# A change to a kernel

A Trainium2 kernel in raw Bass. Each change is traced through the code before it is run; then its result is given, and at the end why.

## The inputs

From the reference program:

~~~python
D_MODEL = 1024
BATCH = 1
SEQ = 256
DEPTH = 2
EPS = 1e-6
M_HEADS = 4
M_DH = D_MODEL // 8
M_W = M_HEADS * M_DH
M_CHUNK = 128
CONV_K = 4
B_HEADS = 8
B_DH = D_MODEL // 16
B_W = B_HEADS * B_DH
MOBA_BLOCK = 256
MOBA_TOPK = 3
MOBA_QCHUNK = 64
C_HEADS = 8
C_DH = D_MODEL // 16
C_VDH = 2 * C_DH
C_W = C_HEADS * C_VDH
C_QBLOCK = 128
PEER_HEADS = 8
PEER_NKEYS = 128
PEER_N = PEER_NKEYS * PEER_NKEYS
PEER_DK = 256
PEER_TOPK = 16
PEER_TOK_CHUNK = 128
IN_EVEN = 4 * M_W + 2 * M_HEADS + 3 * B_W
MIX_EVEN = M_W + B_W
IN_ODD = 4 * C_HEADS * C_DH + C_HEADS * C_VDH
N_EVEN = (DEPTH + 1) // 2
N_ODD = DEPTH // 2
DEPTH_2 = 1
HEAD_DIM = 64
MEM_LEN = 256
GRID_W = 64
NA_HEADS = D_MODEL // (2 * HEAD_DIM)
NA_WIN_ROWS = 8
NA_WIN_COLS = 16
DIL_PAIRS = ((128, 1), (512, 4), (2048, 16))
DIL_GROUPS = len(DIL_PAIRS)
DIL_HEADS_PER_GROUP = D_MODEL // (4 * HEAD_DIM)
DIL_HEADS = DIL_GROUPS * DIL_HEADS_PER_GROUP
DIL_BLOCK = 128
MEM_HEADS = 4
T5_BUCKETS = 32
T5_MAX_DIST = 1024
def setup_inputs(seed=0):
    out = dict(first_inputs(seed))
    for name, value in second_inputs(seed + 1).items():
        if name != "x":
            out[name + "_2"] = value
    return out
def setup_inputs(seed=0):
    import zlib
    import numpy as np
    out = dict(_drawn_inputs(seed))
    spreads = {}
    factors = {'norm_mix_g': 2.987,
     'ev_igate_b': 8.0,
     'ev_mnorm_g': 2.896,
     'ev_qn_g': 3.937,
     'ev_kn_g': 5.23,
     'od_qn_g': 4.071,
     'od_kn_g': 3.066,
     'g_mix_2': 2.908,
     'qk_gain_2': 3.791,
     't5_table_2': 3.173,
     'g_mem_2': 8.0,
     'b_r1_2': 50.44,
     'b_r2_2': 27.112,
     'od_onorm_g': 3.363,
     'na_rpb_2': 5.596,
     'g_ffn_2': 8.0}
    for name, (base, spread) in spreads.items():
        noise = np.random.default_rng([zlib.crc32(name.encode()), seed]).standard_normal(out[name].shape)
        drawn = base * np.exp(spread * noise) if base else spread * noise
        out[name] = jnp.asarray(drawn.astype(out[name].dtype))
    for name, factor in factors.items():
        out[name] = (out[name] * factor).astype(out[name].dtype)
    return out
~~~

## The kernel

This version passes the check below. Parts that the changes do not touch are left out, as marked.

~~~python
import math
from contextlib import ExitStack
import numpy as np
import concourse.bass as bass
from concourse import mybir
F32 = mybir.dt.float32
U32 = mybir.dt.uint32
ALU = mybir.AluOpType
ACT = mybir.ActivationFunctionType
AX = mybir.AxisListType
P = 128
HALF = P // 2
D = 1024
S = 256
T = S // P
KT = D // P
EPS = 1e-6
NEG = -1e30
RING = 4
CH = 512
# ... lines 21 to 27 left out
PEER_H, NKEYS, TOPK = 8, 128, 16
# ... lines 29 to 31 left out
PICKS = 2 * UNITS * TOPK
ROWS = 8
DIAGS = 8
IN1, OUT1, WQ1 = 12, 4, 8
PARTS = IN1 + OUT1 + WQ1
# ... lines 37 to 43 stand in the diff
FULL = CAP
PIECES = 12
C_ID, C_DIST, C_MASKT, C_NAM, C_BLK, C_IOTA = 0, 128, 512, 768, 832, 960
C_SEL = C_IOTA + P
C_N = C_SEL + 1
# ... lines 49 to 60 left out
def shape_constants():
# ... lines 62 to 65 left out
    c[:, C_DIST:C_DIST + 3 * P] = np.where(dist >= 0, dist, -NEG)
# ... lines 67 to 85 left out
    for g, (win, dil) in enumerate(DIL_PAIRS):
        dmask[:, g] = np.where((rel % dil == 0) & (n <= win // 2), 0, NEG)
    return c, onehot, dmask
def weight_stream():
# ... lines 90 to 92 left out
    for n in (2, 3, 0, 1):
        slots.append(("ada", view("ada_w", 0, n * CH), [("part", n), ("quarters", n)]))
    vecs = [("vec", view("ada_w", l, n * CH), [("sum" if l == 0 or n >= 10 else "row", l, n)])
            for l in range(2) for n in range(12) if l or n >= 4]
    for i in MIX_VECS:
        vecs[i] = ("mix", vecs[i][1], [("part", vecs[i][2][0][2]), ("fold", *vecs[i][2][0][1:])])
    def rows(name, w, c0, dst):
# ... lines 100 to 142 left out
def attention_segments(stage, v):
# ... lines 144 to 147 left out
    def unit(chunk, base, parts):
        u = len(units)
        units.append(dict(chunk=chunk, base=base, n=len(parts), first=len(segs)))
        for i, (qt, kt, b, bias, val) in enumerate(parts):
# ... lines 152 to 160 left out
def last_segments(v):
# ... lines 162 to 168 left out
    for h in range(NA_HEADS):
        bias = [na_bias[:, h, (2 - 2 * t) * GRID_W:(2 - 2 * t) * GRID_W + S] for t in range(T)]
        home = (flat_y, flat_h)[h // 4][:, h % 4 * CH:(h % 4 + 1) * CH]
        seg(h, 0, 4, h, bias, (zn, 64 * h), home, 0, [stat[:, 2 * h + t:2 * h + t + 1] for t in range(T)])
    wide = [spare[:, 0:3 * CH], spare[:, 3 * CH:6 * CH], flat_y[:, 0:3 * CH], flat_h[:, 0:3 * CH]]
    for pair in range(2):
        for g in range(DIL_GROUPS):
            for h in (2 * pair, 2 * pair + 1):
# ... lines 177 to 179 left out
                seg(NA_HEADS + h, 8, 14, i, bias, (zn, 512 + 64 * i), wide[h][:, g * CH:(g + 1) * CH], free,
                    [stat[:, 16 + 6 * h + 3 * t + g:17 + 6 * h + 3 * t + g] for t in range(T)], g == 0, g == DIL_GROUPS - 1)
    for h in range(MEM_HEADS):
        home = (flat_y[:, 3 * CH:4 * CH], flat_h[:, 3 * CH:4 * CH], work[:, 0:CH], work[:, CH:2 * CH])[h]
# ... lines 184 to 186 left out
def program(nc, a, out):
    ctx = ExitStack()
    with ctx:
        ctx.enter_context(nc.allow_non_contiguous_dma(reason="small parameter columns"))
        def sb(name, shape, dt=F32):
            return ctx.enter_context(nc.sbuf_tensor(name, shape, dt))
        def sem(name):
            return ctx.enter_context(nc.semaphore(name))
        x = sb("x", [P, T, D])
        h = sb("h", [P, T, D])
        y_g2 = sb("y_g2", [P, 4 * D])
        y = y_g2[:, 0:T * D].rearrange("p (t n) -> p t n", t=T)
        g2 = y_g2[:, T * D:4 * D].rearrange("p (l n) -> p l n", l=2)
        hT = sb("hT", [P, KT, S])
        mod = sb("mod", [P, 5 * D])
        arena = sb("arena", [P, 32768])
        ring = arena[:, 0:RING * KT * CH].rearrange("p (r n) -> p r n", r=RING)
        zbuf = arena[:, 16384:24576]
        tk = arena[:, 24576:30720]
# ... lines 206 to 212 stand in the diff
        convw = cst[:, C_CONV:C_CONV + 32].rearrange("p (c n) -> p c n", c=8)
        gate_w = cst[:, C_GATE:C_GATE + 64].rearrange("p (k c) -> p k c", k=KT)
        gw36 = cst[:, C_ROUTE:C_ROUTE + 288].rearrange("p (k c) -> p k c", k=KT)
        ada_rows = sb("ada_rows", [P, 3, CH])
        small = sb("small", [P, 64])
        nmax = sb("nmax", [P, 8])
        den = sb("den", [P, 8])
        eps = sb("eps", [P, 1])
        ones1 = sb("ones1", [P, 1])
        rbias = cst[:, C_GATE:C_GATE + 36]
        modc = cst[:, C_GATE + 48:C_GATE + 64]
        lam_rows = sb("lam_rows", [P, 4, 64])
        onorm_t = sb("onorm", [P, P])
        onorm = onorm_t[:, :]
        ident = cst[:, C_ID:C_ID + P]
        quarter = cst[:, C_SEL:C_SEL + 1]
        flat_h = h[:, :, :].rearrange("p t n -> p (t n)")
        mix_part = [flat_h[:, CH:2 * CH], flat_h[:, 3 * CH:4 * CH]]
        ada_part = [work[:, 0:CH], work[:, CH:2 * CH]]
        dist = cst[:, C_DIST:C_DIST + 3 * P]
        maskT = cst[:, C_MASKT:C_MASKT + S]
        na_mask = cst[:, C_NAM:C_NAM + GRID_W]
        blk = cst[:, C_BLK:C_BLK + P]
        iota_cap = cst[:, C_IOTA:C_IOTA + CAP]
        iota = cst[:, C_IOTA:C_IOTA + TOPK]
        memv = ada_rows[:, 0, :].rearrange("p (t n) -> p t n", t=T)
        mem_rows = [y[:, 0, :], h[:, 0, :]]
        rowbuf = [arena[:, 2048 * b:2048 * (b + 1)] for b in ROW_HOMES]
        ring1 = [mod[:, 0:2048], tk[:, 4096:6144]]
        ring2 = [work[:, :], ring1[1]]
        zq = zbuf[:, 0:1024].rearrange("p (h n) -> p h n", h=C_HEADS)
        zk = zbuf[:, 1024:3072].rearrange("p (h n) -> p h n", h=C_HEADS)
        zv = zbuf[:, 3072:5120].rearrange("p (t n) -> p t n", t=T)
        zt1 = zbuf[:, 5120:5632].rearrange("p (b c n) -> p b c n", b=2, c=2)
        squares = [work[:, 512 * b:512 * (b + 1)] for b in range(2)]
        soft = [[work[:, 0:512], work[:, 512:1024], h[:, t, 0:512], h[:, t, 512:1024]] for t in range(T)]
        softT = [work[:, 1536:2048], zbuf[:, 5632:6144]]
        root64 = work[:, 1024:1536]
        na_bias = mod[:, 2048:5120].rearrange("p (h j) -> p h j", h=NA_HEADS)
        dil_bias = tk[:, 0:12 * 384].rearrange("p (i j) -> p i j", i=12)
        def zt(c):
            b, c = (zbuf, c) if c < 16 else (mod, c - 16)
            return b[:, c * S:(c + 1) * S]
        def zt2(c):
            b, c = (zbuf, c) if c < 16 else (mod, c - 16)
            return b[:, c * S:(c + 2) * S]
        def chunks(c, n):
            b, c = (zbuf, c) if c < 16 else (mod, c - 16)
            return b[:, c * S:(c + n) * S].rearrange("p (c n) -> p c n", c=n)
        zn = zbuf[:, 4096:4096 + T * 1536].rearrange("p (t n) -> p t n", t=T)
        gp = ctx.enter_context(nc.psum_tensor("gp", [P, 2, 512], F32))
        sp_ = ctx.enter_context(nc.psum_tensor("scores", [P, 2, 512], F32))
# ... lines 265 to 270 left out
        loaded = sem("loaded")
        c_ready = sem("c_ready")
        w_landed = [sem(f"w_landed{i}") for i in range(RING)]
# ... lines 274 to 298 left out
        x_ready = sem("x_ready")
# ... lines 300 to 377 left out
        r_mm = sem("r_mm")
# ... lines 379 to 381 left out
        p_in = [sem(f"p_in{i}") for i in range(AHEAD)]
        p_used = sem("p_used")
        e_up = sem("e_up")
        e_act = sem("e_act")
        e_sig = sem("e_sig")
        e_down = sem("e_down")
# ... lines 388 to 393 stand in the diff
        sel_ready = sem("sel_ready")
        gath_done = sem("gath_done")
        selt_done = sem("selt_done")
        selt_moved = sem("selt_moved")
# ... lines 398 to 407 left out
        for n, (name, _, _) in enumerate(slots):
# ... lines 409 to 412 left out
        place, before, use, taken, held = [], [], [], {}, [0] * RING
        for n, (name, _, _) in enumerate(slots):
            kind = name if name == "ada" else "vec" if name in ("vec", "mix") else "last" if name in ("in2", "out2") else "query" if name == "wq0" else "lead"
            order = turns_of[kind]
            r = order[taken.get(kind, 0) % len(order)]
            taken[kind] = taken.get(kind, 0) + 1
# ... lines 419 to 423 left out
        for m, n in enumerate(phase_slots["in0"]):
# ... lines 425 to 435 left out
        order += [(n, t) for t in range(T) for n in phase_slots["out2"]]
        group_of = {grp: g for g, grp in enumerate(order)}
# ... lines 438 to 492 left out
        def last_bank(i):
            return (sp_ if i < 8 or i // 2 % 2 else gp)[:, i % 2, :]
# ... lines 495 to 497 left out
        def norm_bank(stage_name, b):
            return op[:, 1, :] if stage_name == "moba" else (sp_[:, 0, :], sp_[:, 1, :], op[:, 0, :])[b]
# ... lines 500 to 511 left out
        picks = zbuf[:, 6144:8192]
# ... lines 513 to 534 left out
        EXP_ROWS = [{row + 2: u for row, (u, stage) in rows.items() if stage == 4} for rows in PICK_ROWS]
# ... lines 536 to 543 left out
        ml_rows = tk[0:4, 3072:3072 + 9 * S].rearrange("p (r n) -> p r n", r=9)
        I_, F_, A_, E_, B_, G_, NM_, EM_, ONE_ = (ml_rows[:, i, :] for i in range(9))
        ml_cols = small[:, 0:16].rearrange("p (c t h) -> p c t h", c=2, t=T)
        t5_hot = tk[0:T5_BUCKETS, 5376:5376 + TW]
        t5_mask = flat_y[0:DIL_HPG, 0:3 * TW]
# ... lines 549 to 554 stand in the diff
        route = zbuf[:, 6400:6400 + 256]
        route_u = zbuf[:, 6656:6688].bitcast(U32)
        hot0 = zbuf[:, 6688:6704].rearrange("p (t n) -> p t n", t=T)
        hot1 = zbuf[:, 6704:6720].rearrange("p (t n) -> p t n", t=T)
        picked_in = zbuf[:, 6720:6784].rearrange("p (t n) -> p t n", t=T)
        w_in = zbuf[:, 7064:7128].rearrange("p (t n) -> p t n", t=T)
        picked = zbuf[:, 6800:6864].rearrange("p (t n) -> p t n", t=T)
        rank = zbuf[:, 6864:6928].rearrange("p (t n) -> p t n", t=T)
        w_over = zbuf[:, 6928:6992].rearrange("p (t n) -> p t n", t=T)
        below = zbuf[:, 6992:7056].rearrange("p (t n) -> p t n", t=T)
        over = zbuf[:, 7056:7058]
        flag = zbuf[:, 7058:7059].bitcast(U32)
        all_ones = gvec[:, 0:P]
        earlier = gvec[:, P:2 * P]
        xe = mod[:, 0:1024].rearrange("p (k n) -> p k n", k=KT)
        eout = mod[:, 1024:2048]
        selT = mod[:, 2048:2304].rearrange("p (t n) -> p t n", t=T)
        sel = mod[:, 2304:2560].rearrange("p (t n) -> p t n", t=T)
        selg = mod[:, 2560:2816].rearrange("p (t n) -> p t n", t=T)
        hid = mod[:, 2816:3328].rearrange("p (f n) -> p f n", f=4)
        hid_rows = mod[:, 3328:3840]
# ... lines 576 to 579 left out
        def spill_view(s, j):
            return moe_slot[s].rearrange("p (k c) -> p k c", k=KT if j < 2 else 4)
        def spill_src(j, e):
            v = w_e[j].rearrange("e (k p) n -> p e k n", p=P)
            if isinstance(e, int):
                return v[:, e, :, :]
            return v[:, bass.ds(e, 1), :, :].rearrange("p o k n -> p (o k) n")
        def piece_place(q, n):
            if isinstance(q, int) and q == 0 and n < AHEAD:
                return n
# ... lines 590 to 599 stand in the diff
            return a["moe_pieces"][bass.ds(q, 1), n, :, :].rearrange("o p n -> p (o n)")
# ... lines 601 to 607 stand in the diff
                    slot_free(sync, before[n])
                sync.dma_start(ring[:, place[n], :], a["w_slots"][n]).then_inc(w_landed[place[n]], 16)
            for n in range(phase_slots["in2"][0]):
                load_weights(n)
            sync.wait_ge(h_ready, T)
            sync.wait_ge(y_ready, 1)
            for q in range(q_of(T, 2)):
                if q == WQ1:
                    sync.wait_ge(sub_done, 4 + PEER_H)
                    sync.dma_start(keys, a["peer_keys"][1].rearrange("c n d -> n c d")).then_inc(loaded, 16)
# ... lines 618 to 621 left out
            sync.wait_ge(x_ready, T + 5)
            for t in range(T):
                sync.dma_start(mem_rows[t], a["mem_2"][0][t * P:(t + 1) * P, :]).then_inc(loaded, 16)
# ... lines 625 to 628 left out
            for n in range(phase_slots["in2"][0], phase_slots["in2"][0] + RING):
                sync.wait_ge(vsum, rows_left(place[n]))
                sync.dma_start(ring[:, place[n], :], a["w_slots"][n]).then_inc(w_landed[place[n]], 16)
            for n in range(phase_slots["in2"][0] + RING, len(slots)):
                load_weights(n)
            def first_piece(n):
                sync.dma_start(moe_slot[n], piece_src(0, n)).then_inc(p_in[n], 16)
            def next_piece(q, n):
                r = piece_place(q, n)
                sync.dma_start(moe_slot[r], piece_src(q, n)).then_inc(p_in[r], 16)
            for n in range(2):
# ... lines 640 to 653 stand in the diff
            for n in range(PIECES):
                sync.wait_ge(p_used, PIECES + n - (AHEAD if n < AHEAD - MOE_RING else MOE_RING) + 1)
                next_piece(1, n)
            with sync.Fori(2, QUADS) as q:
                for n in range(PIECES):
                    sync.wait_ge(p_used, q * PIECES + (n - MOE_RING + 1))
                    next_piece(q, n)
            for n in range(4):
                sync.wait_ge(scat_read, 4 * (QUADS - 1) + 2 * n + 2)
# ... lines 663 to 665 left out
            with sync.If(sync.value_load(flag[0:1, 0:1], min_val=0, max_val=2 * S) > 0):
                sync.wait_ge(p_used, PIECES * QUADS)
                for s in range(MOE_RING):
                    e, j = divmod(s, 3)
                    sync.dma_start(spill_view(s, j), spill_src(j, e)).then_inc(p_in[s], 16)
                with sync.Fori(1, N_EXP // 2) as i:
                    for s in range(MOE_RING):
# ... lines 673 to 677 left out
                        sync.dma_start(spill_view(s, j), spill_src(j, i * 2 + e)).then_inc(p_in[s], 16)
                sync.wait_ge(x_ready, 6 * T + 1)
# ... lines 680 to 684 left out
        def _(pool):
# ... lines 686 to 690 left out
            def load_gain(n, src):
                if n >= 1:
                    pool.wait_ge(gvec_used, T * n)
                row = bass.AP(tensor=src.tensor, offset=src.offset, ap=[[0, P], [1, D]])
                pool.dma_start(gvec[:], row).then_inc(gvec_in, 16)
            def gate_and_square():
                pool.wait_ge(sig_done, 1)
                pool.wait_ge(lam_in, 48)
                pool.tensor_tensor(mo_sig, mo_sig, mnorm.unsqueeze(1).to_broadcast([P, T, CH]), ALU.mult).then_inc(sig_done, 1)
                pool.wait_ge(mm_read, M_HEADS)
                for t in range(T):
                    pool.tensor_tensor(h[:, t, 0:CH], y[:, t, 0:CH], y[:, t, 0:CH], ALU.mult).then_inc(hn_sq, 1)
            def divide_causal():
                for j in range(len(causal)):
                    pool.wait_ge(d_inv, j + 1)
                    for t in range(T):
                        rows = causal_logits(j, t)
                        k = 2 * (j % 4) + t
                        ins = pool.tensor_tensor(rows, rows, den[:, k:k + 1].to_broadcast([P, (t + 1) * P]), ALU.mult)
                    ins.then_inc(scale_ready, 1)
            def divide_last():
                for sg in last_segs:
                    u = sg["u"]
                    pool.wait_ge(d_inv, U0 + u + 1)
                    rows = sg["home"].rearrange("p (t n) -> p t n", t=T)
                    inv = den_last[:, 2 * u:2 * u + 2].unsqueeze(2).to_broadcast([P, T, S])
                    pool.tensor_tensor(rows, rows, inv, ALU.mult).then_inc(scale_ready, 1)
# ... lines 718 to 737 left out
            pool.dma_start(lam_rows[:], bass.AP(tensor=a["od_lam"].tensor, offset=0, ap=[[0, P], [64, 4], [1, 64]])).then_inc(lam_in, 16)
# ... lines 739 to 763 left out
            pool.wait_ge(x_ready, 4 * T + 1)
# ... lines 765 to 776 left out
        def _(pe):
            def project(name, part=slice(None), tile=None):
                for n in phase_slots[name][part]:
# ... lines 780 to 783 left out
                    for j, grp in enumerate(groups):
# ... lines 785 to 789 left out
                        bank = gp[:, g % 2, :]
                        if grp[0] == "part":
# ... lines 792 to 796 left out
                        elif grp[0] == "fold":
# ... lines 798 to 801 left out
                            mm = pe.matmul(bank[r:r + 1, :], ident[0:24, 12 * l + m:12 * l + m + 1], ada_b[:, :], start=False, stop=True)
                        elif grp[0] == "quarters":
# ... lines 804 to 806 left out
                            mm = pe.matmul(bank, ident[0:24, m:m + 1].to_broadcast([24, P]), ada_b[:, :], start=False, stop=True)
# ... lines 808 to 815 left out
                        elif grp[0] == "rows":
# ... lines 817 to 831 left out
                                mm = pe.matmul(bank[:, 0:S], hT[:, k, P:S], w[:, k, grp[1]:grp[1] + S],
                                               start=k == 0, stop=k == KT - 1)
                        else:
                            for c in range(2):
                                for k in range(KT):
# ... lines 837 to 846 stand in the diff
                    turn_rows(src[:, t, :], halves)
            def turn_rows(rows, halves=2):
                for b in range(halves):
                    n = turned[0]
                    if n >= 2:
                        pe.wait_ge(turn_moved, n - 1)
                    for c in range(4):
                        k = 4 * b + c
                        mm = pe.transpose(tp[:, n % 2, c * P:(c + 1) * P], rows[:, k * P:(k + 1) * P], ident)
# ... lines 856 to 861 left out
            def turn_normed(t, normed):
                for b in range(2):
# ... lines 864 to 866 left out
                    for c in range(4):
                        k = 4 * b + c
                        mm = pe.transpose(tp[:, n % 2, c * P:(c + 1) * P], h[:, t, k * P:(k + 1) * P], ident)
# ... lines 870 to 882 left out
            def head_spread(stage_name, i):
# ... lines 884 to 888 left out
                for half in range(2):
                    r = 32 * j + 16 * half
                    mm = pe.matmul(tp[64 * half:64 * (half + 1), i % 2, :], ident[:, r:r + 1].to_broadcast([P, 64]),
# ... lines 892 to 930 left out
            def last_values(p):
                for i in (2 * p, 2 * p + 1):
# ... lines 933 to 937 left out
                    for c in range(T):
                        rows, c0 = sg["v"]
# ... lines 940 to 1009 left out
            def causal_values(p):
                for j in (2 * p, 2 * p + 1):
# ... lines 1012 to 1014 left out
                    rows, c0 = causal[j]["v"]
# ... lines 1016 to 1077 left out
            def mlstm():
                pe.wait_ge(silu_done, 8)
                pe.wait_ge(gates_c, 1)
                def scores(hh):
# ... lines 1082 to 1088 left out
                    pe.matmul(sp_[:, hh % 2, S:S + P], k[:, P:S], q[:, P:S], start=True, stop=True).then_inc(mm_s, 1)
# ... lines 1090 to 1115 left out
            def turn_keys(l):
                if l == 0:
                    pe.wait_ge(keys_in, 16)
                else:
                    pe.wait_ge(loaded, 16 * (NLOADS + 1))
# ... lines 1121 to 1195 left out
            def part(t, p):
# ... lines 1197 to 1212 left out
            def sum_squares(t, j):
                pe.wait_ge(d_sq, 4 * t + j + 1)
                pe.matmul(sp_[32 * j:32 * (j + 1), 0, :], blk[:, 48:80], squares[j % 2], start=True, stop=True).then_inc(d_sqsum, 1)
# ... lines 1216 to 1342 left out
            pe.wait_ge(loaded, 16 * NLOADS)
# ... lines 1344 to 1376 left out
            for m in range(RING):
# ... lines 1378 to 1390 left out
            keep_clock("wq0", 6)
# ... lines 1392 to 1396 left out
            project("out2", tile=0)
            project("out2", slice(0, 1), tile=1)
            turn_normed(0, 4 * T + 1)
            project("out2", slice(1, 2), tile=1)
            hT_ready()
            route_tile(0)
# ... lines 1403 to 1412 stand in the diff
                    for b in range(2):
                        if not (isinstance(i, int) and e2 == 0):
                            pe.wait_ge(e_act, i * 4 + (2 * e2 + b - 1))
                        bank = (sp_ if j == 0 else gp)[:, b, :]
# ... lines 1417 to 1422 left out
                pe.wait_ge(p_in[s0 + 2], i * 16 + (loop[s0 + 2] + 16))
                w = moe_slot[s0 + 2].rearrange("p (k c) -> p k c", k=4)
                pe.wait_ge(e_act, i * 4 + (2 * e2 + 2))
                for t in range(T):
                    for n in range(2):
                        if not (isinstance(i, int) and e2 == 0):
# ... lines 1429 to 1431 left out
                            mm = pe.matmul(bank, aT[:, f, t * P:(t + 1) * P], w[:, f, n * 512:(n + 1) * 512],
                                           start=f == 0, stop=f == 3)
                        mm.then_inc(e_down, 1)
            pe.wait_ge(r_done, 1)
# ... lines 1436 to 1442 stand in the diff
                pe.wait_ge(sel_ready, p + 1)
                if not first(p):
                    pe.wait_ge(xe_moved, p + 1)
                for k in range(KT):
# ... lines 1447 to 1452 left out
            def up(p):
# ... lines 1454 to 1458 left out
                for j in range(2):
                    for kk in range(4):
# ... lines 1461 to 1463 left out
                        r = piece_place(p, n)
                        pe.wait_ge(p_in[r], piece_landed(p, n))
                        w = moe_slot[r].rearrange("p (e k c) -> p e k c", e=QUAD, k=2)
                        for k in range(2):
                            for e in range(QUAD):
                                c = slice(e * CAP, (e + 1) * CAP)
                                mm = pe.matmul(gp[c, j, :], xe[:, 2 * kk + k, c], w[:, e, k, :],
                                               start=kk + k == 0, stop=kk == 3 and k == 1, skip_group_check=True)
                        mm.then_inc(p_used, 1)
            def turn_hidden(p):
                pe.wait_ge(up_act, p + 1)
                for f in range(4):
                    mm = pe.transpose(gp[:, 0, f * P:(f + 1) * P], hid_rows[:, f * P:(f + 1) * P], ident)
# ... lines 1477 to 1485 left out
            def scatter_piece(n):
                pe.wait_ge(down_moved, QUADS + n)
                if n == 0:
                    pe.wait_ge(selt_moved, QUADS * 2)
                for t in range(T):
                    if n >= 2:
                        pe.wait_ge(scat_read, 4 * (QUADS - 1) + 2 * (n - 2) + t + 1)
                    pe.matmul(piece_bank(n, t), selT[:, t, :], eout[:, n * S:(n + 1) * S], start=True, stop=True).then_inc(scat_done, 1)
            def turn_sel(p, before):
                pe.wait_ge(sel_ready, p + 1)
                for t in range(T):
                    if before:
                        pe.wait_ge(scat_read, p * 4 - (1 - t))
                    pe.transpose(tp[:, t, 0:P], selg[:, t, :], ident).then_inc(selt_done, 1)
            def down(p):
                pe.wait_ge(hid_moved, p + 1)
                if not first(p):
                    pe.wait_ge(down_moved, p)
# ... lines 1504 to 1514 stand in the diff
                        scatter_piece(b)
            gather_pair(0)
            pe.wait_ge(over_ready, 1)
            pe.matmul(tp[:, 1, 0:1], all_ones, over[:, 0:1], start=True, stop=True).then_inc(over_sum, 1)
# ... lines 1519 to 1524 left out
            with pe.Fori(1, QUADS - 1) as p:
# ... lines 1526 to 1531 left out
            last = QUADS - 1
# ... lines 1533 to 1537 left out
            with pe.If(pe.value_load(flag[0:1, 0:1], min_val=0, max_val=2 * S) > 0):
                pe.wait_ge(scat_read, 4 * QUADS + 4)
                pe.wait_ge(down_moved, QUADS + 3)
# ... lines 1541 to 1546 left out
        def _(act):
# ... lines 1548 to 1552 left out
            def move(name, part=slice(None), tile=None):
                for n in phase_slots[name][part]:
                    for i, grp in enumerate(slots[n][2]):
# ... lines 1556 to 1559 left out
                        bank = gp[:, g % 2, :]
                        if grp[0] == "part":
                            dst = (mix_part if name == "mix" else ada_part)[grp[1] % 2]
                        elif grp[0] == "quarters":
                            dst = mod[:, grp[1] * CH:(grp[1] + 1) * CH]
                        elif grp[0] == "sum":
                            _, l, m = grp
                            dst = mod[:, m * CH:(m + 1) * CH] if m < 10 else g2[:, l, (m - 10) * CH:(m - 9) * CH]
# ... lines 1568 to 1721 left out
            def move_keys(l):
                act.wait_ge(keys_t, l + 1)
                act.activation(keysT, sp_[:, 1, 0:S].rearrange("p (c n) -> p c n", c=2), ACT.Copy).then_inc(keys_m, 1)
# ... lines 1725 to 1732 left out
            def exp_scores(u):
                act.wait_ge(top_ready, u + 1)
                part = gate[:, col(TOPK * u):col(TOPK * u) + TOPK]
                act.activation(part, part, ACT.Exp).then_inc(gate_e, 1)
            weighed = [0]
            def weigh_row(n):
# ... lines 1739 to 1746 left out
                act.activation(diag[:, n % DIAGS, :], ident, ACT.Copy, scale=coef[:, c:c + 1]).then_inc(diag_ready, 1)
# ... lines 1748 to 1758 left out
            def first_layer_rows():
                for s in range(2, 126):
# ... lines 1761 to 1765 left out
                    if s >= 26 and (s - 26) % 4 == 0 and (s - 26) // 4 < 6:
                        i = (s - 26) // 4
                        act.wait_ge(ada_spread, i + 1)
                        act.activation(mod[:, (4 + i) * CH:(5 + i) * CH], gp[:, i % 2, :], ACT.Copy).then_inc(ada_moved, 1)
# ... lines 1770 to 1816 left out
            def head_exp(t, hh):
                nk = (t + 1) * P
                act.wait_ge(a_max, C_HEADS * t + hh + 1)
                for c in range(2):
                    k = 2 * (hh % 4) + c
                    part = soft[t][hh % 4][:, c * S:c * S + nk]
# ... lines 1823 to 1831 left out
            def second_layer(t):
                base = SLOTS * (t + 1)
                for s in range(2, 126):
# ... lines 1835 to 1845 left out
                    if s == 27:
                        act.wait_ge(d_sqsum, 4 * t + 4)
                        act.activation(root64, sp_[:, 0, :], ACT.Sqrt, scale=1.0 / 64, bias=eps[:, 0:1]).then_inc(d_sqroot, 1)
# ... lines 1849 to 1875 left out
            def half_root(n):
                act.wait_ge(sumsq, 4 + 2 * (n - 3 - 2 * T))
                act.wait_ge(d_sumsq, n + 1)
                act.activation(small[:, 21:22], small[:, 47:48], ACT.Sqrt, scale=1.0 / D, bias=small[:, 48:49]).then_inc(d_root, 1)
            def memory_rows():
# ... lines 1881 to 1889 left out
                act.activation(zt2(22), gp[:, 0, :], ACT.Copy).then_inc(d_moved, 1)
                rows_to(THIRD + 41)
                act.wait_ge(d_mm, q_of(T, 2))
                act.activation(memv, gp[:, 1, :].rearrange("p (t n) -> p t n", t=T), ACT.Copy).then_inc(d_moved, 1)
# ... lines 1894 to 1905 left out
            act.wait_ge(loaded, 16 * NLOADS)
# ... lines 1907 to 1980 left out
            def silu(p):
                act.wait_ge(p_used, p * PIECES + 8)
                act.activation(hid_rows, gp[:, 0, :], ACT.Silu).then_inc(up_silu, 1)
            def move_hidden(p):
                act.wait_ge(hid_turned, p + 1)
                act.activation(hid, gp[:, 0, :].rearrange("p (f n) -> p f n", f=4), ACT.Copy).then_inc(hid_moved, 1)
# ... lines 1987 to 1990 left out
            def move_last():
                for n in range(4):
                    act.wait_ge(p_used, PIECES * QUADS - 3 + n)
                    act.activation(eout[:, n * S:(n + 1) * S], sp_[:, n // 2, n % 2 * S:(n % 2 + 1) * S], ACT.Copy).then_inc(down_moved, 1)
            def move_down(p):
                act.wait_ge(p_used, p * PIECES + PIECES)
                act.activation(eout, sp_[:, :, :].rearrange("p b n -> p (b n)"), ACT.Copy).then_inc(down_moved, 1)
# ... lines 1998 to 2021 left out
        def _(v):
# ... lines 2023 to 2027 left out
            def input_norm():
# ... lines 2029 to 2031 left out
                v.tensor_scalar(small[:, 60:62], small[:, 60:62], 1.0 / D, EPS, ALU.mult, ALU.add).then_inc(sumsq, 1)
# ... lines 2033 to 2035 left out
                for t in range(T):
                    v.scalar_tensor_tensor(out=h[:, t, :], in0=x[:, t, :], scalar=small[:, 58 + t:59 + t],
                                           in1=gvec[:], op0=ALU.mult, op1=ALU.mult).then_inc(gvec_used, 1)
# ... lines 2039 to 2196 left out
            def weigh_and_gate():
# ... lines 2198 to 2219 left out
                v.sem_inc(t5_sum, 1)
# ... lines 2221 to 2239 left out
            def mlstm():
# ... lines 2241 to 2257 left out
                def divide(hh):
# ... lines 2259 to 2268 left out
                    v.sem_inc(mm_read, 1)
# ... lines 2270 to 2291 left out
            def memory_scale(t):
# ... lines 2293 to 2296 left out
                for hh in range(M_HEADS):
                    rows = y[:, t, P * hh:P * (hh + 1)]
# ... lines 2299 to 2302 left out
            def first_residual(t):
                v.wait_ge(gemm_moved, group_of[phase_slots["out0"][-1], t] + 1)
                link(v.tensor_tensor(y[:, t, :], y[:, t, :], modrow(2), ALU.mult))
                v.tensor_tensor(x[:, t, :], x[:, t, :], y[:, t, :], ALU.add).then_inc(x_ready, 1)
                v.wait_ge(x_ready, t + 1)
# ... lines 2308 to 2317 left out
            def pick_round(rows, best, where, r):
                part = slice(8 * r, 8 * r + 8)
# ... lines 2320 to 2396 left out
            def retrieved(l, t):
# ... lines 2398 to 2401 left out
                v.sem_inc(sum_read, 1)
                v.tensor_tensor(x[:, t, :], x[:, t, :], y[:, t, :], ALU.add).then_inc(x_ready, 1)
                v.wait_ge(x_ready, (T + 1, T + 3, T + 5, T + 6)[2 * l + t])
# ... lines 2405 to 2419 left out
            def sum_of_squares(t):
                link(v.tensor_tensor_reduce(h[:, t, :], x[:, t, :], x[:, t, :], 1.0, 0.0, ALU.mult, ALU.add, small[:, 20:21]))
                v.tensor_scalar(small[:, 20:21], small[:, 20:21], 1.0 / D, EPS, ALU.mult, ALU.add).then_inc(d_sumsq, 1)
# ... lines 2423 to 2445 left out
            def second_layer(t):
                base = SLOTS * (t + 1)
                for s in range(2, 125):
# ... lines 2449 to 2485 left out
                    if s == 75:
                        v.wait_ge(d_moved, q_of(t, IN1 + OUT1))
                        link(v.tensor_tensor(y[:, t, :], y[:, t, :], modrow(2), ALU.mult))
                        v.tensor_tensor(x[:, t, :], x[:, t, :], y[:, t, :], ALU.add).then_inc(x_ready, 1)
                        v.wait_ge(x_ready, T + 2 * t + 2)
# ... lines 2491 to 2502 left out
            def last_residual(t, b):
# ... lines 2504 to 2506 left out
                v.tensor_tensor(x[:, t, c], x[:, t, c], gp[:, g % 2, :], ALU.add).then_inc(gemm_moved, 1)
                v.wait_ge(gemm_moved, g + 1)
            def first_half_sum(n):
                v.wait_ge(sumsq, n)
                v.tensor_scalar(small[:, 48:49], small[:, 46:47], 1.0 / D, EPS, ALU.mult, ALU.add).then_inc(d_sumsq, 1)
# ... lines 2512 to 2521 left out
            def mix2_norm(t):
# ... lines 2523 to 2528 left out
                v.sem_inc(h_ready, 1)
            def last_retrieved():
# ... lines 2531 to 2533 left out
                for b in range(2):
                    c = slice(b * CH, (b + 1) * CH)
                    v.tensor_tensor(x[:, 1, c], x[:, 1, c], y[:, 1, c], ALU.add).then_inc(x_ready, 1)
                v.wait_ge(x_ready, 4 * T + 1)
            def mix2_norm_halves():
# ... lines 2539 to 2547 left out
                v.sem_inc(h_ready, 1)
            def memory_rows():
# ... lines 2550 to 2552 left out
                for t in range(T):
                    rows_to(THIRD + 14 + 2 * t)
                    v.wait_ge(loaded, 16 * (NLOADS + 3))
                    link(v.tensor_tensor_reduce(squares, mem_rows[t], mem_rows[t], 1.0, 0.0, ALU.mult, ALU.add,
                                                small[:, 60 + t:61 + t]))
                v.tensor_scalar(small[:, 60:62], small[:, 60:62], 1.0 / D, EPS, ALU.mult, ALU.add).then_inc(sumsq, 1)
# ... lines 2559 to 2562 left out
                for t in range(T):
                    rows_to(THIRD + 20 + t)
                    v.scalar_tensor_tensor(out=mem_rows[t], in0=mem_rows[t], scalar=small[:, 58 + t:59 + t],
                                           in1=gvec[:], op0=ALU.mult, op1=ALU.mult).then_inc(gvec_used, 1)
                    v.wait_ge(gvec_used, 3 * T + t + 1)
                    v.sem_inc(h_ready, 1)
# ... lines 2569 to 2574 left out
            v.wait_ge(loaded, 16 * NLOADS)
# ... lines 2576 to 2583 left out
            v.sem_inc(y_ready, 1)
# ... lines 2585 to 2587 left out
            for c in range(2):
                link(v.tensor_tensor_reduce(y[:, 0, 0:64], lam_rows[:, 2 * c, :], lam_rows[:, 2 * c + 1, :], 1.0, 0.0,
                                            ALU.mult, ALU.add, small[:, 40 + c:41 + c]))
            v.sem_inc(lam_s, 1)
# ... lines 2592 to 2617 left out
            v.sem_inc(y_ready, 1)
            for t in range(T):
                last_residual(t, 0)
                last_residual(t, 1)
                v.sem_inc(x_ready, 1)
                last_norm(t)
# ... lines 2624 to 2629 stand in the diff
            gm = route[:, 80:96].rearrange("p (t n) -> p t n", t=T)
            fsel = route[:, 96:112].rearrange("p (t n) -> p t n", t=T)
            fm = route[:, 112:128].rearrange("p (t n) -> p t n", t=T)
            ge = route[:, 128:136].rearrange("p (t n) -> p t n", t=T)
            p1 = route[:, 136:138]
# ... lines 2635 to 2643 left out
            v.wait_ge(r_mm, 1)
# ... lines 2645 to 2682 left out
            quad = [P, T, QUAD, CAP]
            sel_e, selg_e = (q.rearrange("p t (e n) -> p t e n", e=QUAD) for q in (sel, selg))
# ... lines 2685 to 2689 left out
            v.tensor_tensor(sel_e, sel_e, picked[:, :, 0:QUAD].unsqueeze(3).to_broadcast(quad), ALU.mult).then_inc(sel_ready, 1)
# ... lines 2691 to 2717 left out
            def take_up(p):
                v.wait_ge(up_silu, p + 1)
                v.tensor_tensor(hid_rows, hid_rows, gp[:, 1, :], ALU.mult).then_inc(up_act, 1)
# ... lines 2721 to 2725 left out
            def add_last():
                for n in range(4):
                    for t in range(T):
                        v.wait_ge(scat_done, 4 * (QUADS - 1) + 2 * n + t + 1)
# ... lines 2730 to 2748 left out
            def expert(e2, i):
                for b in range(2):
# ... lines 2751 to 2754 left out
                    v.tensor_tensor(aT[:, 2 * b:2 * b + 2, :], uT[:, 2 * b:2 * b + 2, :],
                                    gp[:, b, :].rearrange("p (c n) -> p c n", c=2), ALU.mult).then_inc(e_act, 1)
# ... lines 2757 to 2766 left out
            v.wait_ge(scat_read, 4 * QUADS + 4)
# ... lines 2768 to 2778 left out
            v.sem_inc(x_ready, T)
# ... lines 2780 to 2782 left out
def kernel(**inputs):
# ... lines 2784 to 2795 left out
    cst, hot, dmask = shape_constants()
# ... lines 2797 to 2824 left out
~~~

## The check

Each version is built for the chip and then run in the instruction-level simulator with its race detector on. The run must end, and the outputs must be finite and agree with the reference within bounds. A version can fail by a data race, a semaphore race, a deadlock, NaN or inf, wrong values, a read of memory that it has not written, or a refusal by the build. The simulator fills memory that was never written with NaN and refuses most reads of bytes that still belong to an earlier tile. The race detector takes semaphore waits and drains, with what follows from them, as order. Queue order serves between TensorE's matmuls and transposes, except in the row-tile case below; on another engine it does not order a compute instruction's write after an earlier compute instruction's read, whatever the distance. It also counts as data races, when nothing orders them, two engines on one PSUM bank and 32-partition quadrant, reads included; two matmuls from different row tiles of one tiling mode into one bank and quadrant; and two Pool instructions in which different Q7 cores both read or both write the same 16 partitions, the cores being counted from each operand's start partition. A wait on an engine's compute instruction covers its earlier compute instructions. Most reads of SBUF or PSUM bytes last written under another tensor's name are refused, padding included.

## Change 1, to the kernel above

~~~diff
--- before.py
+++ after.py
@@ -37,7 +37,7 @@
 N_EXP, N_GRP, PER_GRP = 32, 4, 8
 ROW_HOMES = (0, 1, 2, 3, 4, 5, 6, 7)
 MOE_RING = 6
-AHEAD = 8
+AHEAD = 10
 QUAD = 4
 QUADS = N_EXP // QUAD
 CAP = P // QUAD
@@ -206,7 +206,8 @@
         work = arena[:, 30720:32768]
         gvec = sb("gvec", [P, D])
         cst = sb("cst", [P, C_ALL])
-        ada_b = sb("ada_b", [24, CH])
+        ada_b_t = sb("ada_b", [P, CH])
+        ada_b = ada_b_t[0:24, :]
         cact = cst[:, C_COND:C_COND + KT]
         gains = cst[:, C_GAIN:C_GAIN + 10]
         mix1_g = cst[:, C_MIX1:C_MIX1 + KT]
@@ -388,6 +389,7 @@
         e_acc = sem("e_acc")
         out_done = sem("out_done")
         rank_done = sem("rank_done")
+        earlier_ready = sem("earlier_ready")
         over_ready = sem("over_ready")
         over_sum = sem("over_sum")
         flag_ready = sem("flag_ready")
@@ -549,6 +551,15 @@
         t5_tab = flat_y[0:T5_BUCKETS, 3 * CH:3 * CH + 12]
         na_pad = tk[0:NA_HEADS * NDR, 5888:5888 + RW]
         moe_slot = [ring[:, place[len(slots) - RING + i], :] for i in range(RING)] + [zbuf[:, 0:4096], tk[:, 0:4096], arena[:, 28672:32768], y_g2[:, :]]
+        def down_piece(q, n):
+            if isinstance(q, int) and q == 0 and n in BITS:
+                quarters = [b[:, c:c + S] for b in BITS[n] for c in range(0, b.shape[1], S)]
+                return lambda e, f: quarters[4 * e + f]
+            w = moe_slot[piece_place(q, n)].rearrange("p (e f c) -> p e f c", e=QUAD, f=4)
+            return lambda e, f: w[:, e, f, :]
+        BITS = {8: (zbuf[:, 4096:6144], zbuf[:, 7168:8192], mod[:, 3840:4864]),
+                9: (ada_rows[:, :, :].rearrange("p r n -> p (r n)"), gvec[:, 2 * P:D], cst[:, C_DIST:C_DIST + 768], mod[:, 4864:5120],
+                    lam_rows[:, :, :].rearrange("p r n -> p (r n)"), ada_b_t[:, :])}
         aT = zbuf[:, 4096:5120].rearrange("p (c n) -> p c n", c=4)
         uT = zbuf[:, 5120:6144].rearrange("p (c n) -> p c n", c=4)
         w_gate = zbuf[:, 6144:6144 + T * N_EXP].rearrange("p (t n) -> p t n", t=T)
@@ -590,10 +601,8 @@
             return (n + PIECES - AHEAD) % MOE_RING
         def piece_landed(q, n):
             if isinstance(q, int) and q == 0 and n < AHEAD:
-                return 16
-            if piece_place(q, n) < 4:
-                return q * 32 + (32 if n >= AHEAD else 16)
-            return q * 32 + (16 if n >= MOE_RING else 0)
+                return 16 * len(BITS.get(n, (0,)))
+            return q * 32 + 16 * (2 + (n - AHEAD) // MOE_RING)
         def piece_src(q, n):
             if isinstance(q, int):
                 return a["moe_pieces"][q, n]
@@ -601,7 +610,7 @@
         @block.sync
         def _(sync):
             sync.dma_start(cst[:], a["cst"]).then_inc(loaded, 16)
-            sync.dma_start(ada_b[:], a["ada_b"].rearrange("l (n c) -> (l n) c", n=12)).then_inc(loaded, 16)
+            sync.dma_start(ada_b, a["ada_b"].rearrange("l (n c) -> (l n) c", n=12)).then_inc(loaded, 16)
             sync.dma_start(x[:], a["x"][0].rearrange("(t p) n -> p t n", p=P)).then_inc(loaded, 16)
             def load_weights(n):
                 if before[n] is not None:
@@ -640,14 +649,23 @@
                 held = len(slots) - RING + n
                 sync.wait_ge(gemm_done, group_end(held))
                 first_piece(n)
+            def first_bits(n, part):
+                c = 0
+                for i, bit in enumerate(BITS[n]):
+                    if i in part:
+                        sync.dma_start(bit, a["moe_pieces"][0, n][:, c:c + bit.shape[1]]).then_inc(p_in[n], 16)
+                    c += bit.shape[1]
             sync.wait_ge(y_ready, 2)
-            for n in range(RING, MOE_RING + 1):
+            for n in range(RING, MOE_RING + 2):
                 first_piece(n)
+            first_bits(8, (0, 1, 2))
+            first_bits(9, (0, 3, 4, 5))
             sync.wait_ge(gemm_done, g_n)
             for n in range(2, RING):
                 first_piece(n)
-            sync.wait_ge(x_ready, 5 * T + 1)
-            first_piece(MOE_RING + 1)
+            sync.wait_ge(r_mm, 1)
+            sync.wait_ge(earlier_ready, 1)
+            first_bits(9, (1, 2))
             for n in range(AHEAD, PIECES):
                 sync.wait_ge(p_used, n - AHEAD + 1)
                 next_piece(0, n)
@@ -837,10 +855,10 @@
                                     mm = pe.matmul(bank[:, c * S:(c + 1) * S], w[:, k, grp[1] + c * P:grp[1] + (c + 1) * P],
                                                    hT[:, k, :], start=k == 0, stop=k == KT - 1)
                         mm.then_inc(gemm_done, 1)
-            def keep_clock(name, n):
+            def keep_clock(name, n, rows=cst[:, 0:CH]):
                 pe.wait_ge(gemm_moved, last_group[name])
                 for _ in range(n):
-                    pe.matmul(gp[:, 0, :], ident, cst[:, 0:512], start=True, stop=True)
+                    pe.matmul(gp[:, 0, :], ident, rows, start=True, stop=True)
             turned = [0]
             def turn(src, halves=2):
                 for t in range(T):
@@ -1403,10 +1421,10 @@
             turn_normed(1, 5 * T + 1)
             hT_ready()
             route_tile(1).then_inc(r_mm, 1)
-            keep_clock("out2", 4)
+            keep_clock("out2", 4, h[:, 0, 0:CH])
             def expert(s0, i):
                 e2 = s0 // 3
-                loop = [piece_landed(QUADS - 1, PIECES - 4 + r if r < 4 else r + 2) for r in range(MOE_RING)]
+                loop = [max(piece_landed(QUADS - 1, n) for n in range(PIECES) if piece_place(QUADS - 1, n) == r) for r in range(MOE_RING)]
                 for j in range(2):
                     pe.wait_ge(p_in[s0 + j], i * 16 + (loop[s0 + j] + 16))
                     w = moe_slot[s0 + j].rearrange("p (k c) -> p k c", k=KT)
@@ -1436,7 +1454,7 @@
             pe.matmul(tp[:, 0, 0:N_EXP], earlier, picked[:, 0, :], start=True, stop=True)
             pe.matmul(tp[:, 0, N_EXP:2 * N_EXP], all_ones, picked[:, 0, :], start=True, stop=False)
             pe.matmul(tp[:, 0, N_EXP:2 * N_EXP], earlier, picked[:, 1, :], start=False, stop=True).then_inc(rank_done, 1)
-            keep_clock("out2", 1)
+            keep_clock("out2", 1, h[:, 0, 0:CH])
             def first(p):
                 return isinstance(p, int) and p == 0
             def gather_pair(p):
@@ -1504,11 +1522,11 @@
                 for b in range(4):
                     r = piece_place(p, 8 + b)
                     pe.wait_ge(p_in[r], piece_landed(p, 8 + b))
-                    w = moe_slot[r].rearrange("p (e f c) -> p e f c", e=QUAD, f=4)
+                    w = down_piece(p, 8 + b)
                     for f in range(4):
                         for e in range(QUAD):
                             c = slice(e * CAP, (e + 1) * CAP)
-                            mm = pe.matmul(sp_[c, b // 2, b % 2 * S:(b % 2 + 1) * S], hid[:, f, c], w[:, e, f, :],
+                            mm = pe.matmul(sp_[c, b // 2, b % 2 * S:(b % 2 + 1) * S], hid[:, f, c], w(e, f),
                                            start=f == 0, stop=f == 3, skip_group_check=True)
                     mm.then_inc(p_used, 1)
                     if isinstance(p, int) and p == QUADS - 1:
@@ -2624,6 +2642,7 @@
             link(v.memset(gvec[:, 0:2 * P], 1.0))
             link(v.memset(earlier[:, 0:1], 0.0))
             link(v.tensor_scalar(earlier[:, 1:P], maskT[:, 0:P - 1], 0.0, None, ALU.is_equal))
+            v.sem_inc(earlier_ready, 1)
             v.wait_ge(r_in, 32)
             gl8 = route[:, 0:16].rearrange("p (t n) -> p t n", t=T)
             fine = route[:, 16:80].rearrange("p (t n) -> p t n", t=T)
~~~

### Trace

1. Hunks in order.
- `AHEAD` 8→10: length of `p_in`, `piece_place`, `piece_landed`, sync waits.
- `ada_b` becomes `ada_b_t[0:24, :]` of a [P, CH] tensor.
- New semaphore `earlier_ready`.
- `down_piece` and `BITS`: pieces 8 and 9 of quad 0 lie in parts of zbuf, mod, ada_rows, gvec, cst, lam_rows and ada_b_t.
- `piece_landed` is rewritten.
- The `ada_b` load takes the AP.
- Sync: `first_bits`; piece 7 is issued at `y_ready` 2; waits on `r_mm` and `earlier_ready`.
- `keep_clock` gets `rows`; two calls read `h[:, 0, 0:CH]`.
- `expert`'s `loop` is a max over pieces.
- `down` uses `w(e, f)`.
- Vector increments `earlier_ready`.

2. Slots. `(n + PIECES - AHEAD) % MOE_RING` is now (n+2)%6. Quad 0: n=10→0, n=11→1. Quad 1: n=0..11 → 2,3,4,5,0,1,2,3,4,5,0,1. Twelve is twice six, so later quads repeat this. Pieces 8 and 9 of quad 0 return 8 and 9, beyond the eight entries of `moe_slot`. Does anything index it there? In `down`, `down_piece` takes the `n in BITS` branch before touching `moe_slot`; `first_piece` is called for 0..7 only. `up` handles 0..7. No index error.

3. Reuse waits. Quad 0 n=10 waits `p_used` 1 (piece 0 used), n=11 waits 2. Quad 1, n<4: 12+n-10+1 = 3,4,5,6, the uses of pieces 2..5, which are the former holders of slots 2..5. n=4: 12+4-6+1=11, piece 10 of slot 0. n=5: 12. n=6: 13, quad 1 piece 0 in slot 2. Middle trip q=4, n=0: 48-5=43, global piece 42, which is quad 3 n=6 in slot 2. Last, q=7, n=11: 84+6=90, global piece 89 = quad 7 n=5, slot 1. Every overwrite follows its reader.

4. Landed values. q=0: 16 for 0..7, 48 for piece 8, 96 for piece 9. n=10: 32, slot 0 having had piece 0 and piece 10. q=1: n=0 gives 32+16*(2-2)=32, matching pieces 2 and 1:0. n=4 gives 48 (0, 10, 1:4). n=9 gives 48 (5, 1:3, 1:9). n=10 gives 64. q=2, n=0 gives 64, four DMAs in slot 2. q=7, n=11: 224+32=256, sixteen DMAs. The formula agrees with the counts, and a negative floor division behaves as needed (-10//6=-2, -6//6=-1).

5. The spill loop. `max` gives 256 for slots 0 and 1, and 240 for slots 2..5. Slots 0 and 1 receive 2+14 DMAs, the others 1+14 = 15. The added 16 is then the first spill load. The values match.

6. Shared semaphores in flight. Three DMAs share `p_in[8]`, six share `p_in[9]`. The Trainium skill, under DMA, warns that two transfers on one semaphore can fill a count early. Here the only waits are 48 and 96, the full totals, so no partial set satisfies them. No other DMA later increments either.

7. Shapes. `BITS[8]`: 2048+1024+1024=4096. `BITS[9]`: 1536+768+768+256+256+512=4096. All widths are multiples of 256, hence 16 quarters; `quarters[4 * e + f]` matches `"p (e f c)"`. `first_bits` advances `c` even for skipped parts, so parts 1 and 2 copy source columns 1536..3072 as they should. Each quarter is a [128, 256] fp32 SBUF moving operand, legal for TensorE. The reads carry the name under which the DMA wrote.

8. `ada_b`: 24→128 partitions at the same bytes per partition, so no space growth. `ada_b[:, :]` on the AP still gives 24 rows. Rows 24..127 are first written by the piece DMA before PE reads them. Three more semaphores; the total is not printed in full.

9. gvec and cst. Vector's `link(v.memset(gvec[:, 0:2 * P], 1.0))` and `tensor_scalar(earlier[:, 1:P], maskT...)` precede the `earlier_ready` increment. Could that increment pass an unfinished maskT read? A bare `sem_inc` is sequencer work, but `link` stands on the read; elsewhere its results are consumed directly by the next Vector instruction, so it carries a wait, although its body is left out. Vector's earlier reads of gvec in `last_norm` are covered by the same point. gvec[0:256] is outside the DMA's 256..1024.

10. cst columns 128..895 are overwritten: dist, maskT, na_mask and the first half of blk. Live afterwards: ident 0..127, iota 960 onward, rbias from `C_GATE` on, all outside. PE's warm-up matmuls once read `cst[:, 0:512]`. The earlier calls precede `route_tile(1).then_inc(r_mm, 1)`, and sync waits for `r_mm`; the calls after it now read h. This closes the hazard the new placement would have made.

11. h as a warm-up operand: is it written, and is it rewritten meanwhile? `turn_normed(0, ...)` already read all of h tile 0 on PE, after its wait, and no printed line rewrites h after the norm. The output goes to gp bank 0 under the unchanged `gemm_moved` wait.

12. Early placements at `y_ready` 2. zbuf[4096:6144] held `zn`; zbuf[7168:8192] is above `w_in`'s end at 7128; mod[3840:5120] held `na_bias`, above `hid_rows`' end at 3840. `ada_rows` held `memv`; lam_rows and ada_b served much earlier work. Before the change, this same point already released zbuf[0:4096], tk[0:4096] and the arena from 28672, which includes work[0:1024], the home of the last two memory heads. The increment stands just before Vector's `last_residual` loop, after the attention code. Whether the last PE read of `memv` is before it lies in lines 2592-2617, left out. Lines 576-579 could also name mod above 3840; they are not shown.

13. Piece 7 formerly waited `x_ready` 11 and now goes at `y_ready` 2. It fills y and g2. The printed `last_residual` does `x + gp` with no y operand. The old wait released y before `last_norm(1)`, so that norm cannot have used y unguarded. g2 holds gates for the two PEER layers, whose last use precedes `x_ready` 9. flat_y as a probability home belongs to the attention. Nothing printed reads y after this point.

14. Deadlock. Sync now waits `r_mm` and `earlier_ready` before piece 10. PE reaches `r_mm` with weights already issued; Vector increments `earlier_ready` before `r_in`, and needs no piece. `down(0)` waits 96 on `p_in[9]`, all issued by then. Piece 10 needs `p_used` 1, from `up(0)`, which uses pieces 0..7 only. No cycle. aT and uT over zbuf[4096:6144] belong to the spill, long after `down(0)`.

15. Weighing. Counts, slots, shapes and waits agree throughout. The riskiest new access is the DMA into `ada_rows` and `zbuf[:, 4096:6144]` at `sync.wait_ge(y_ready, 2)`; that line closes it provided the attention's last reads precede it, as the older release of work suggests. Second is the cst overwrite, closed by `r_mm` and `earlier_ready`. The forecast is a pass, with a race as the remaining risk.

Verdict before the run: it passes the check (chance of passing: 77 in 100).

### Result

The version passed the check. It also gave the right result on a Trainium2 chip.

## Why change 1 passed

A near version failed with a data race:

~~~text
RaceCondition: Single-core race (core 0)
WRITE(cst) without proper synchronization with prior op READ(cst) which is PE instruction #4488, but this WRITE is only synchronized with PE instructions through #4484. The current op is SDMA packets on HWDGE queue of SP (qSPDynamicHW) engines 0,1,2,3,4,5,6,7,8,9,10,11,12,13,14,15 (#143 on engine 0).
Prior Instruction I-8465 :  PE Matmult out=[dt.float32@gp_set:[[1024, 128], [1, 512]]] in=[dt.float32@cst_set:[[1501, 128], [1, 512]], dt.float32@cst_set:[[1501, 128], [1, 128]]] start_tensor_calc=True stop_tensor_calc=True tile_size=(128, 128) tile_position=(0, 0) 
[cut]
~~~

From that version to this one:

~~~diff
--- before.py
+++ after.py
@@ -856,8 +856,8 @@
                                                    hT[:, k, :], start=k == 0, stop=k == KT - 1)
                         mm.then_inc(gemm_done, 1)
-            def keep_clock(name, n):
+            def keep_clock(name, n, rows=cst[:, 0:CH]):
                 pe.wait_ge(gemm_moved, last_group[name])
                 for _ in range(n):
-                    pe.matmul(gp[:, 0, :], ident, cst[:, 0:512], start=True, stop=True)
+                    pe.matmul(gp[:, 0, :], ident, rows, start=True, stop=True)
             turned = [0]
             def turn(src, halves=2):
@@ -1422,5 +1422,5 @@
             hT_ready()
             route_tile(1).then_inc(r_mm, 1)
-            keep_clock("out2", 4)
+            keep_clock("out2", 4, h[:, 0, 0:CH])
             def expert(s0, i):
                 e2 = s0 // 3
@@ -1455,5 +1455,5 @@
             pe.matmul(tp[:, 0, N_EXP:2 * N_EXP], all_ones, picked[:, 0, :], start=True, stop=False)
             pe.matmul(tp[:, 0, N_EXP:2 * N_EXP], earlier, picked[:, 1, :], start=False, stop=True).then_inc(rank_done, 1)
-            keep_clock("out2", 1)
+            keep_clock("out2", 1, h[:, 0, 0:CH])
             def first(p):
                 return isinstance(p, int) and p == 0
~~~

The place most easily broken is the new home of piece 9. `BITS[9]` includes `cst[:, C_DIST:C_DIST + 768]`, columns 128 to 895, filled by `first_bits(9, (1, 2))`. The sync queue issues that DMA after `sync.wait_ge(r_mm, 1)`, which covers PE only through `route_tile(1).then_inc(r_mm, 1)`.

The near version still ran `keep_clock("out2", 4)` after that increment. Its matmuls read `cst[:, 0:512]`, overlapping the DMA in columns 128 to 511. The message fits: the write to `cst` is synchronised through PE #4484, while the reader is #4488, a `[1, 512]` read of `cst_set` with output in `gp_set`. Likely #4484 is the `r_mm` matmul and #4488 the fourth of the four warm-up matmuls.

Here `keep_clock("out2", 4, h[:, 0, 0:CH])` takes the moving rows from `h`. The stationary `ident` is columns 0 to 127, outside the DMA, so no 512-column read of `cst` remains after `r_mm`. The later call with count 1 had the same fault and is changed too.

The deciding rule comes from the check and the message: a write must be ordered after every earlier read, and a semaphore wait on an engine's compute instruction covers that instruction and its earlier compute instructions, but not the later ones. By the Trainium skill on DMA, the semaphore wait is made by the issuing sequencer before dispatch.

The trace in hindsight. The forecast was right. Step 10 decided it: calls before `r_mm` are covered by the wait, and "the calls after it now read h". The near version's message confirms that hazard. Step 15 ranked it second, behind the `y_ready` placements.

Recounted: slots (n+2)%6, waits 3 to 6, 11, 43 and 90, landed values 32, 48, 64, 240 and 256, and both `BITS` widths of 4096 agree.

Steps 9, 12 and 13 rested on left-out lines or inference: the body of `link`, the last readers of `memv`, `mod` above 3840, and the last uses of `y` and `g2`. The pass settles these for the simulator's detector. The chip's right result shows good values on that run, but does not by itself prove the order.

To carry over. When a DMA is given part of a constant buffer as a new home, list every engine read of those columns issued after the increment that the DMA waits for, including warm-up matmuls whose results nobody uses.
